# A change to a kernel

A Trainium2 kernel in raw Bass. Each change is traced through the code before it is run; then its result is given, and at the end why.

## The inputs

From the reference program:

~~~python
D_MODEL = 1024
BATCH = 1
SEQ = 256
DEPTH = 2
N_MIXERS = 2
SSM_GROUP = 16
SSM_GROUPS = D_MODEL // SSM_GROUP
SSM_STATE = 64
DT_MIN = 1e-3
DT_MAX = 1e-1
SSM_C_STD = 0.5
SB_HEADS = 16
SB_HEAD_DIM = D_MODEL // SB_HEADS
Q_BLOCK = 128
FFN_HIDDEN = -(-8 * D_MODEL // (3 * 256)) * 256
DEEPNORM_ALPHA = (2 * DEPTH) ** 0.25
DEEPNORM_BETA = (8 * DEPTH) ** -0.25
LN_EPS = 1e-5
N_SSM_LAYERS = (DEPTH + 1) // 2
N_SB_LAYERS = DEPTH // 2
ATT_HEADS = 8
ATT_KV_HEADS = 2
ATT_HEAD_DIM = 64
ATT_GROUP = ATT_HEADS // ATT_KV_HEADS
WINDOW = 128
ATT_BLOCK = 128
ROPE_DIM = ATT_HEAD_DIM // 4
ROPE_THETA = 500000.0
M_HEADS = 4
M_QK_DIM = 64
M_V_DIM = 128
M_CHUNK = 64
D_FF = 4 * D_MODEL
EPS = 1e-6
ATT_Q_W = ATT_HEADS * ATT_HEAD_DIM
ATT_KV_W = ATT_KV_HEADS * ATT_HEAD_DIM
M_QK_W = M_HEADS * M_QK_DIM
M_V_W = M_HEADS * M_V_DIM
IN_WIDTHS = (ATT_Q_W, ATT_KV_W, ATT_KV_W, M_QK_W, M_QK_W, M_V_W, M_V_W, 2 * M_HEADS, 2 * D_MODEL)
D_IN = sum(IN_WIDTHS)
def setup_inputs(seed=0):
    out = dict(first_inputs(seed))
    for name, value in second_inputs(seed + 1).items():
        if name != "x":
            out[name + "_2"] = value
    return out
def setup_inputs(seed=0):
    import zlib
    import numpy as np
    out = dict(_drawn_inputs(seed))
    spreads = {}
    factors = {'ssm_a_re': 8.0,
     'norm_mix_2': 2.983,
     'att_q_norm_2': 8.0,
     'att_k_norm_2': 8.0,
     'att_sinks_2': 5.766,
     'm_head_norm_2': 6.953}
    for name, (base, spread) in spreads.items():
        noise = np.random.default_rng([zlib.crc32(name.encode()), seed]).standard_normal(out[name].shape)
        drawn = base * np.exp(spread * noise) if base else spread * noise
        out[name] = __import__('jax').numpy.asarray(drawn.astype(out[name].dtype))
    for name, factor in factors.items():
        out[name] = (out[name] * factor).astype(out[name].dtype)
    return out
~~~

## The kernel

This version passes the check below. Parts that the changes do not touch are left out, as marked.

~~~python
from contextlib import ExitStack
import numpy as np
import concourse.bass as bass
from concourse import mybir
F32 = mybir.dt.float32
F32R = mybir.dt.float32r
I32 = mybir.dt.int32
ACT = mybir.ActivationFunctionType
ALU = mybir.AluOpType
AX = mybir.AxisListType.X
LN_EXP = "natural_log_exp_and_others"
P = 128
T = 256
D = 1024
KT = D // P
FFN = 2816
FF = 4096
ALPHA = 4.0 ** 0.25
LN_EPS, RMS_EPS = 1e-5, 1e-6
RING = 3
CH = 2048
HALF = CH // 2
SG, SH, SP, SL = 64, 16, 64, 8
SC = T // SL
SB_HEADS, HD = 16, 64
# ... lines 26 to 33 left out
CONST = {}
# ... lines 35 to 39 left out
def constants():
# ... lines 41 to 59 left out
    half = rd // 2
# ... lines 61 to 64 left out
    for b in (0, HD):
        for f in range(half):
            rot[b + half + f, b + f] = -1.0
            rot[b + f, b + half + f] = 1.0
        cos[b:b + half], cos[b + half:b + rd] = np.cos(ang), np.cos(ang)
        sin[b:b + half], sin[b + half:b + rd] = np.sin(ang), np.sin(ang)
# ... lines 71 to 83 left out
    put("sgn", sgn)
    return c
class Count:
    def __init__(self):
        self.n = 0
    def one(self):
        self.n += 1
# ... lines 91 to 100 stand in the diff
        return lambda i: [v[:, :, bass.ds(i * 256 + col, 256)]]
    def pair(m, gate):
        v = m.rearrange("(k p) (two n) -> two p k n", p=P, two=2)
        return lambda i: [v[1 - gate, :, :, bass.ds(i * P, P)], v[gate, :, :, bass.ds(i * P, P)]]
    def kt2(m):
        v = m.rearrange("(c k p) n -> p c k n", k=2, p=P)
        return lambda i: [v[:, bass.ds(i, 1), :, :]]
    def branch(a, m):
        va = a.rearrange("(k p) n -> p k n", p=P)
        vm = m.rearrange("(k p) n -> p k n", p=P)
        return lambda i: [(va, vm)[i % 2][:, :, 512 * (i // 2):512 * (i // 2) + 512]]
# ... lines 112 to 124 stand in the diff
               Gemm(f"o{l}", 2, "kt8", "sig_o", kt8(win, 1792), x=4 + 2 * l),
               Gemm(f"gates{l}", 8, "kt8", "sig_g", kt8(win, IN_QKVO + IN_IF), x=4 + 2 * l, layer=l),
# ... lines 127 to 133 stand in the diff
    for g in gs:
        g.c0, g.bank0 = c, bank
        g.gated0, g.act0, g.relu0, g.resid0 = cnt["gated"], cnt["act"], cnt["relu"], cnt["resid"]
        g.in_hid = prev_hid0 if prev else 0
        if g.evac in ("copy", "sig_o", "sig_g"):
            cnt["act"] += g.n
        elif g.evac == "gated":
            cnt["gated"] += g.n
        elif g.evac == "relu2":
            cnt["relu"] += g.n
        elif g.evac == "resid":
            cnt["resid"] += 4
        before = cnt["hid"]
# ... lines 147 to 153 stand in the diff
        if g.name.startswith("gates"):
            cnt["hid"] += 8
        prev_hid0, prev = before, g
        g.run0 = 0
        c += g.n
        if g.shape == "kt8":
            bank += g.n
# ... lines 161 to 164 left out
def stack(nc, w, out):
    gemms, n_chunks = plan(w)
    G = {g.name: g for g in gemms}
    ctx = ExitStack()
    with ctx:
# ... lines 170 to 174 left out
        for name, size in [("const", 4 * N_CONST), ("vec", 512), ("misc", 3072), ("raw", 4 * CH * RING),
                           ("wh", 4 * CH * RING), ("wl", 4 * CH * RING), ("res", 8192), ("xh", 8192), ("xl", 8192),
# ... lines 177 to 187 left out
        res = sb("res", [P, KT, T], "res")
        x_hi = sb("x_hi", [P, KT, T], "xh", 0, F32R)
        x_lo = sb("x_lo", [P, KT, T], "xl", 0, F32R)
        hid_hi = sb("hid_hi", [P, 32, T], "hh", 0, F32R)
        hid_lo = sb("hid_lo", [P, 32, T], "hl", 0, F32R)
        xn = sb("xn", [P, KT, T], "xc")
        sqr = sb("sqr", [P, 2, 512], "sq")
        gate_sb = sb("gate_sb", [P, RING, 512], "sg")
        prod = sb("prod", [P, 512], "zt")
        rstd = sb("rstd", [P, T], "rstd")
        vec_rows = sb("vec_rows", [108, P], "misc")
        vec = sb("vec", [P, 108], "vec")
        PS = ctx.enter_context(nc.psum_tensor("PS", [P, 8, 512], F32))
        acc = PS[:, 4:8, :]
        def C(name, rows=P):
            a, n = CONST[name]
            return const[0:rows, a:a + n]
        def column(kind, l, k):
            first = {"ln_mix_g": 0, "ln_mix_b": 16, "ln_ffn_g": 32, "ln_ffn_b": 48, "norm_mix": 64,
                     "norm_ffn": 80}
            if kind in first:
                c = first[kind] + 8 * l + k
            else:
                c = {"head": 96 + 4 * l + k, "q_norm": 104 + l, "k_norm": 106 + l}[kind]
            return vec[:, c:c + 1]
        ident = C("ident")
        a_count, v_count = Count(), Count()
        sems = {}
        def S(name):
            if name not in sems:
                sems[name] = ctx.enter_context(nc.semaphore(name))
            return sems[name]
        raw_ready = [S(f"raw_ready{s}") for s in range(RING)]
        act_step, dve_step = S("act_step"), S("dve_step")
        hi_done, lo_dve, lo_pool = S("hi_done"), S("lo_dve"), S("lo_pool")
        chunk_done = S("chunk_done")
        sig_done, z_done = S("sig_done"), S("z_done")
        act_done, relu_done, u_done = S("act_done"), S("relu_done"), S("u_done")
# ... lines 226 to 232 stand in the diff
            mid = max(n - head - tail, 0)
            turns = mid // RING
            if turns >= 2:
                with eng.Fori(0, turns) as t:
                    for k in range(RING):
                        body(t * RING + (head + k), (head + k) % RING, t + (head + k) // RING)
                start = head + turns * RING
            else:
                start = head
            for i in range(start, n):
                body(i, i % RING, i // RING)
        def load_chunk(eng, g, idx, k):
            j = g.c0 + idx
            s = (g.c0 + k) % RING
            if not isinstance(j, int) or j >= RING:
# ... lines 248 to 250 left out
            if g.shape == "kt2":
                src = srcs[0].rearrange("p c k n -> p (c k) n")
                parts = [src[:, 0:1, :], src[:, 1:2, :]]
                dst = raw[s][:, :].rearrange("p (k n) -> p k n", k=2)
                dsts = [dst[:, 0:1, :], dst[:, 1:2, :]]
            elif g.evac == "gated":
                parts = srcs
                dst = raw[s][:, :].rearrange("p (k m n) -> p m k n", k=8, m=2)
                dsts = [dst[:, 0], dst[:, 1]]
            else:
                kt = 8 if g.shape == "kt8" else 4
                parts = [srcs[0][:, 0:kt // 2, :], srcs[0][:, kt // 2:kt, :]]
                dst = raw[s][:, :].rearrange("p (k n) -> p k n", k=kt)
# ... lines 264 to 266 left out
        def split_hi(act, c, k, turn):
            s = (c + k) % RING
            act.wait_ge(raw_ready[s], turn * 32 + ((c + k) // RING + 1) * 32)
            nc.scalar.activation(w_hi[s][:, :], raw[s][:, :], ACT.Copy).then_inc(hi_done, 1)
        def split_lo(eng, c, idx, k, half, done):
# ... lines 272 to 275 left out
            e.tensor_tensor(w_lo[s][:, cols], raw[s][:, cols], w_hi[s][:, cols].bitcast(F32),
                              ALU.subtract).then_inc(done, 1)
        def base_of(g):
            return {"gated": (z_done, g.gated0), "relu2": (relu_done, g.relu0), "resid": (resid_done, g.resid0),
                    }.get(g.evac, (act_done, g.act0))
        def gemm_head(g):
            return 3 if base_of(g)[1] == 0 else 1
        def gemm_tensor(pe, g, only=None):
            drained, first = base_of(g)
            def three(dst, lhs_hi, lhs_lo, r_hi, r_lo, start, stop):
                nc.tensor.matmul(dst, lhs_hi, r_hi, start=start, stop=False, skip_group_check=True)
                nc.tensor.matmul(dst, lhs_hi, r_lo, start=False, stop=False, skip_group_check=True)
                return nc.tensor.matmul(dst, lhs_lo, r_hi, start=False, stop=stop, skip_group_check=True)
            def body(idx, k, turn):
                s = (g.c0 + k) % RING
                head = isinstance(idx, int)
                pe.wait_ge(lo_dve, idx + (g.c0 + 1))
                pe.wait_ge(lo_pool, idx + (g.c0 + 1))
                if g.shape == "kt8":
                    bank = (g.bank0 + k) % RING
                    if g.evac == "sig_g":
                        pe.wait_ge(drained, idx + first)
                    elif not head or idx + g.run0 >= RING:
# ... lines 299 to 333 stand in the diff
                    lo = w_lo[s][:, :].rearrange("p (k m n) -> p k m n", k=2, m=8)
                    for kt in range(2):
                        a = hid_hi[:, bass.ds(idx * 2 + kt, 1), :].rearrange("p a t -> p (a t)")
                        b = hid_lo[:, bass.ds(idx * 2 + kt, 1), :].rearrange("p a t -> p (a t)")
                        for m in range(8):
# ... lines 339 to 344 stand in the diff
                return
            chunk_loop(pe, g.n, gemm_head(g) if g.shape == "kt8" else (4 if g.shape == "kt4" else 1),
                       1 if g.shape == "kt2" else 0, body)
        def gemm_scalar(act, g):
            def body(idx, k, turn):
                bank = (g.bank0 + k) % RING
                act.wait_ge(chunk_done, idx + (g.c0 + 1))
                if g.evac == "gated":
                    nc.scalar.activation(gate_sb[:, k, 0:T], PS[:, bank, T:2 * T], g.func).then_inc(sig_done, 1)
                elif g.evac == "relu2":
                    if not isinstance(idx, int) or g.relu0 + idx >= RING:
                        act.wait_ge(u_done, idx + (g.relu0 - 2))
                    nc.scalar.activation(gate_sb[:, k, :], PS[:, bank, :], ACT.Relu).then_inc(relu_done, 1)
                elif g.evac == "copy":
                    nc.scalar.activation(proj(g, idx), PS[:, bank, :], ACT.Copy, scale=g.scale).then_inc(act_done, 1)
                elif g.evac == "sig_o":
                    nc.scalar.activation(sig_o[:, bass.ds(idx * 2, 2), :].rearrange("p a t -> p (a t)"),
                                         PS[:, bank, :], ACT.Sigmoid).then_inc(act_done, 1)
                if not isinstance(idx, int) or g.c0 + idx + RING < n_chunks:
                    split_hi(act, g.c0 + RING, k, turn)
            chunk_loop(act, g.n, 3 if g.evac == "relu2" and g.relu0 == 0 else 0,
                       RING if g.c0 + g.n == n_chunks else 0, body)
        def gates_drain(act, g, idx):
            act.wait_ge(chunk_done, g.c0 + idx + 1)
            nc.scalar.activation(sig_g[:, 2 * idx:2 * idx + 2, :].rearrange("p a t -> p (a t)"), PS[:, 0, :],
                                 ACT.Copy).then_inc(act_done, 1)
# ... lines 371 to 374 left out
        def gates_sigmoid(act, g):
            act.wait_ge(act_done, g.act0 + g.n)
            for t in (0, 8, 4, 12):
                v = sig_g[:, t:t + 4, :].rearrange("p a t -> p (a t)")
                nc.scalar.activation(v, v, ACT.Sigmoid).then_inc(sigg_done, 1)
        def gemm_vector(dve, g):
            def body(idx, k, turn):
                bank = (g.bank0 + k) % RING
                if g.evac == "gated":
                    n = idx + (g.gated0 + 1)
                    dve.wait_ge(sig_done, n)
                    if not isinstance(idx, int) or n > 1:
                        dve.wait_ge(hid_done, idx + g.hid0)
                    hi = hid_hi[:, bass.ds(idx, 1), :].rearrange("p a t -> p (a t)")
                    lo = hid_lo[:, bass.ds(idx, 1), :].rearrange("p a t -> p (a t)")
                    nc.vector.tensor_tensor(prod[:, 0:T], PS[:, bank, 0:T], gate_sb[:, k, 0:T],
                                            ALU.mult).then_inc(z_done, 1)
                    dve.wait_ge(z_done, n)
                    nc.vector.tensor_copy(hi, prod[:, 0:T]).then_inc(gated_hi, 1)
                    dve.wait_ge(gated_hi, n)
                    nc.vector.tensor_tensor(lo, prod[:, 0:T], hi.bitcast(F32), ALU.subtract).then_inc(hid_done, 1)
                elif g.evac == "relu2":
                    n = idx + (g.relu0 + 1)
                    dve.wait_ge(relu_done, n)
                    dve.wait_ge(hid_done, idx + g.hid0)
                    hi = hid_hi[:, bass.ds(idx * 2, 2), :].rearrange("p a t -> p (a t)")
                    lo = hid_lo[:, bass.ds(idx * 2, 2), :].rearrange("p a t -> p (a t)")
                    nc.vector.tensor_tensor(prod[:, :], gate_sb[:, k, :], gate_sb[:, k, :],
                                            ALU.mult).then_inc(u_done, 1)
                    dve.wait_ge(u_done, n)
                    nc.vector.tensor_copy(hi, prod[:, :]).then_inc(relu_hi, 1)
                    dve.wait_ge(relu_hi, n)
# ... lines 407 to 412 stand in the diff
                elif g.evac == "mix" and idx % 2 == 1:
                    mix_vector(dve, g, idx // 2)
                if not isinstance(idx, int) or g.c0 + idx + RING < n_chunks:
                    if g.shape == "kt2" and isinstance(idx, int) and idx == g.n - 1:
                        sum_resid(dve, g)
                    split_lo(dve, g.c0 + RING, idx, k, 0, lo_dve)
                elif g.shape == "kt2" and idx == g.n - 1:
                    sum_resid(dve, g)
# ... lines 421 to 460 stand in the diff
        LN_VEC = [("ln_mix_g", "ln_mix_b", 0), ("ln_ffn_g", "ln_ffn_b", 0), ("ln_mix_g", "ln_mix_b", 1),
                  ("ln_ffn_g", "ln_ffn_b", 1)]
        RMS_VEC = [("norm_mix", 0), ("norm_ffn", 0), ("norm_mix", 1), ("norm_ffn", 1)]
        def x_index(n):
            return n + 1 if n < 3 else n
        def res_wait(eng, n, q):
            if n < 4:
                eng.wait_ge(resid_done, 4 * n + q + 1)
            elif n == 4:
                eng.wait_ge(res_normed, 8 * 3 + 2 * q + 2)
            else:
                eng.wait_ge(resid_done, 4 * (n - 1) + q + 1)
        def norm_tensor(pe, n):
            if n < 4:
                for kt in range(KT):
                    if kt % 2 == 0:
                        res_wait(pe, n, kt // 2)
                    last = nc.tensor.matmul(PS[:, 3, 0:T], C("mean_d"), res[:, kt, :], start=kt == 0, stop=kt == KT - 1)
                last.then_inc(mean_ready, 1)
            for kt in range(KT):
                if kt % 2 == 0:
                    pe.wait_ge(sq_done, 4 * n + kt // 2 + 1)
                last = nc.tensor.matmul(PS[:, 4, 0:T], C("mean_d"), sqr[:, kt // 2 % 2, (kt % 2) * T:(kt % 2 + 1) * T],
                                        start=kt == 0, stop=kt == KT - 1)
                if kt == KT - 1:
                    last.then_inc(var_ready, 1)
                elif kt % 2:
                    last.then_inc(sq_used, 1)
        def norm_scalar(act, n):
            nc.scalar.preload_act_table_set(LN_EXP)
            src = xn if n < 4 else res
            for q in range(4):
                if n < 4:
                    act.wait_ge(centred, 4 * n + q + 1)
                else:
                    res_wait(act, n, q)
                if q >= 2:
                    act.wait_ge(sq_used, 3 * n + q - 1)
                nc.scalar.activation(sqr[:, q % 2, :], src[:, 2 * q:2 * q + 2, :].rearrange("p a t -> p (a t)"),
                                     ACT.Square).then_inc(sq_done, 1)
            act.wait_ge(var_ready, n + 1)
            eps = const[:, CONST["sgn"][0] + (2 if n < 4 else 3):][:, 0:1]
            nc.scalar.activation(rstd[:, :], PS[:, 4, 0:T], ACT.Ln, bias=eps).then_inc(act_step, 1)
            a_count.one()
            act.wait_ge(act_step, a_count.n)
            nc.scalar.activation(rstd[:, :], rstd[:, :], ACT.Exp, scale=-0.5).then_inc(rstd_done, 1)
            if n in (0, 2):
# ... lines 508 to 520 stand in the diff
                for q in range(4):
                    nc.vector.tensor_tensor(xn[:, 2 * q:2 * q + 2, :], res[:, 2 * q:2 * q + 2, :],
                                            PS[:, 3, 0:T].unsqueeze(1).to_broadcast([P, 2, T]),
                                            ALU.subtract).then_inc(centred, 1)
# ... lines 525 to 541 stand in the diff
        sb_soft = [sb(f"sb_soft{i}", [P, 2, 384], "sg" if i == 0 else "extra", 0) for i in range(2)]
        sb_nl = [sb(f"sb_nl{i}", [P, 2, 384], "extra", 3072 * (i + 1)) for i in range(2)]
        sb_w = [sb(f"sb_w{i}", [P, 2, 384], "sg" if i == 0 else "sq", 3072 if i == 0 else 0) for i in range(2)]
        vt_ready, vt_done, z_ready, nl_done = S("vt_ready"), S("vt_done"), S("z_ready"), S("nl_done")
        soft_done, cum_ready, w_done, o_ready = S("soft_done"), S("cum_ready"), S("w_done"), S("o_ready")
        sb_hi, sb_raw = S("sb_hi"), S("sb_raw")
        PAIRS = SB_HEADS // 2
        def z_banks(hp):
            return PS[:, 2 * (hp % 2):2 * (hp % 2) + 2, :]
        def sb_tensor(pe):
            pe.wait_ge(act_done, G["v"].act0 + G["v"].n)
            for half in range(2):
                for f in range(8):
                    last = nc.tensor.transpose(PS[:, 4 + 2 * half + f // 4, (f % 4) * P:(f % 4 + 1) * P],
                                               v_feat[:, f, half * P:(half + 1) * P], ident)
# ... lines 557 to 579 left out
            def outputs(hp):
# ... lines 581 to 583 left out
                if hp >= 2:
                    pe.wait_ge(hid_done, G["v"].hid0 + hp - 1)
# ... lines 586 to 601 left out
        def sb_scalar(act):
            nc.scalar.preload_act_table_set(LN_EXP)
            for i in range(4):
                act.wait_ge(vt_ready, i + 1)
                nc.scalar.activation(v_tok[:, i // 2, 512 * (i % 2):512 * (i % 2) + 512], PS[:, 4 + i, :],
                                     ACT.Copy).then_inc(vt_done, 1)
            for it in range(PAIRS + 1):
                if it < PAIRS:
# ... lines 610 to 613 left out
                    nc.scalar.activation(a[:, :, :], z_banks(it)[:, :, 0:384], ACT.Abs).then_inc(act_step, 1)
                    a_count.one()
                    act.wait_ge(act_step, a_count.n)
                    nc.scalar.activation(a[:, :, :], a[:, :, :], ACT.Exp, scale=-1.0).then_inc(act_step, 1)
                    a_count.one()
                    act.wait_ge(act_step, a_count.n)
                    nc.scalar.activation(a[:, :, :], a[:, :, :], ACT.Ln, bias=1.0).then_inc(soft_done, 1)
# ... lines 621 to 626 left out
        def sb_vector(dve):
            keep = C("sb_keep").unsqueeze(1).to_broadcast([P, 2, P])
            for it in range(PAIRS + 2):
                if it < PAIRS:
# ... lines 631 to 634 left out
                    nc.vector.scalar_tensor_tensor(out=nl[:, :, :], in0=z_banks(it)[:, :, 0:384], scalar=0.0,
                                                   in1=sb_soft[it % 2][:, :, :], op0=ALU.max, op1=ALU.add).then_inc(dve_step, 1)
# ... lines 637 to 642 left out
                if it >= 2:
# ... lines 644 to 646 left out
                    nc.vector.tensor_copy(hid_hi[:, hp, :], o).then_inc(sb_hi, 1)
                    dve.wait_ge(sb_hi, hp + 1)
                    nc.vector.tensor_tensor(hid_lo[:, hp, :], o, hid_hi[:, hp, :].bitcast(F32),
                                            ALU.subtract).then_inc(hid_done, 1)
# ... lines 651 to 746 left out
        def s5_tensor(pe):
# ... lines 748 to 774 left out
            pe.wait_ge(xt_done, KT)
# ... lines 776 to 855 left out
        def s5_scalar(act):
# ... lines 857 to 869 left out
            nc.scalar.activation(tab_c[0][:, :, :].rearrange("p g h -> p (g h)").rearrange("p (a b) -> p a b", a=2),
                                 PS[:, 4:6, :], ACT.Identity, scale=sgn[:, 1:2]).then_inc(tabs_done, 1)
            nc.scalar.activation(tab_c[1][:, :, :].rearrange("p g h -> p (g h)").rearrange("p (a b) -> p a b", a=2),
                                 PS[:, 6:8, :], ACT.Copy, scale=-1.0).then_inc(tabs_done, 1)
            act.wait_ge(ld_x, 16)
            for i in range(2):
                nc.scalar.activation(x_group[:, 32 * i:32 * i + 32, :].rearrange("c g (t h) -> c t g h", h=SH),
                                     x_chunk[:, :, 512 * i:512 * i + 512].rearrange("c t (g h) -> c t g h", h=SH),
                                     ACT.Copy).then_inc(grouped, 1)
            for f in range(KT):
                act.wait_ge(xt_ready, f // 2 * 2 + 2)
                nc.scalar.activation(res[:, f, :].rearrange("p (c t) -> p c t", t=SL), by_token(f), ACT.Copy).then_inc(xt_done, 1)
            for i in range(4):
                act.wait_ge(u_ready, i + 1)
                nc.scalar.activation(u_in[:, 16 * i:16 * i + 16, :].rearrange("p g c -> p (g c)"), PS[:, 4 + i, :],
                                     ACT.Copy).then_inc(u_done5, 1)
            act.wait_ge(vec_t, 1)
            nc.scalar.activation(vec[:, :], PS[:, 4, 0:108], ACT.Copy).then_inc(vec_done, 1)
            for b in range(NB):
                for q in range(4):
# ... lines 890 to 893 left out
                    nc.scalar.activation(s_in[:, 4 * q:4 * q + 4, :].rearrange("p g c -> p (g c)"), PS[:, 2 + n % 2, :],
                                         ACT.Copy).then_inc(e_done, 1)
                for q in range(4):
                    n = 4 * b + q
                    act.wait_ge(k_ready, n + 1)
                    nc.scalar.activation(kern[32 * b:32 * b + SH, 4 * q:4 * q + 4, :].rearrange("h g c -> h (g c)"),
                                         PS[0:SH, n % 2, :], ACT.Copy).then_inc(k_done, 1)
# ... lines 901 to 903 left out
            for b in range(2):
                for two in range(2):
                    for ri in range(2):
                        ins = nc.scalar.activation(dv[SP * two:SP * two + SP, ri, b], ds[SP * ri:SP * ri + SP, b, :, two, :],
                                                   ACT.Copy)
            ins.then_inc(din_act, 1)
# ... lines 910 to 912 left out
            nc.scalar.activation(st[0:SP, 0], rn[0:SP, 0], ACT.Copy).then_inc(st_act, 1)
            nc.scalar.activation(st[SP:P, 1], rn[SP:P, 1], ACT.Copy).then_inc(st_act, 1)
            def mixer_out(f):
# ... lines 916 to 921 left out
                nc.scalar.activation(x_hi[:, f, :], gelu[:, f, :], ACT.Copy).then_inc(xh_done, 1)
            for f in range(KT):
                act.wait_ge(y_ready, 2 * f + 1)
                nc.scalar.activation(*y_places(2 * f), ACT.Copy).then_inc(y_act, 1)
# ... lines 926 to 933 left out
        def y_places(q):
            src = y_bank(q).rearrange("c (g t h) -> c g t h", g=4, h=SH)
            dst = y_chunk[:, :, 4 * q * SH:4 * (q + 1) * SH].rearrange("c t (g h) -> c g t h", h=SH)
# ... lines 937 to 942 left out
        def s5_pool(pool):
# ... lines 944 to 951 left out
            for b in range(NB - 1):
# ... lines 953 to 959 left out
                Q.tensor_tensor(lag_b[b][:, :, :, :], lag_b[b][:, :, :, :], tmp_lag[:, :, :, :], ALU.add).then_inc(lag_step, 1)
        def s5_vector(dve):
# ... lines 962 to 976 left out
            V.tensor_scalar(kk, th, float(1 / (2 * np.pi)), magic, ALU.mult, ALU.add).then_inc(dve_step, 1)
            dve.wait_ge(dve_step, v_count.one())
            V.tensor_scalar(kk, kk, -magic, None, ALU.add).then_inc(dve_step, 1)
            dve.wait_ge(dve_step, v_count.one())
            V.scalar_tensor_tensor(out=r, in0=kk, scalar=-two_pi_hi, in1=th, op0=ALU.mult, op1=ALU.add).then_inc(dve_step, 1)
            dve.wait_ge(dve_step, v_count.one())
            V.scalar_tensor_tensor(out=r, in0=kk, scalar=-two_pi_lo, in1=r, op0=ALU.mult, op1=ALU.add).then_inc(dve_step, 1)
# ... lines 984 to 989 left out
            V.tensor_scalar(ca, ar, -1.0, float(np.pi / 2), ALU.mult, ALU.add).then_inc(arg_cos, 1)
# ... lines 991 to 999 left out
            nr, den, t0, t1, cr, ci = (tb[:, i, :] for i in (13, 14, 15, 16, 17, 18))
            cis = tb[:, 19, :]
            lb_im = pow_im[:, 1, :]
            V.tensor_scalar(nr, pow_re[:, 1, :], -1.0, None, ALU.add).then_inc(dve_step, 1)
# ... lines 1004 to 1006 left out
            V.tensor_tensor(t0, li, li, ALU.mult).then_inc(dve_step, 1)
            dve.wait_ge(dve_step, v_count.one())
            V.tensor_tensor(den, den, t0, ALU.add).then_inc(dve_step, 1)
# ... lines 1010 to 1012 left out
            V.tensor_tensor(t0, nr, lr, ALU.mult).then_inc(dve_step, 1)
# ... lines 1014 to 1016 left out
            V.tensor_tensor(t0, t0, t1, ALU.add).then_inc(dve_step, 1)
            dve.wait_ge(dve_step, v_count.one())
            V.tensor_tensor(cr, t0, den, ALU.mult).then_inc(dve_step, 1)
            dve.wait_ge(dve_step, v_count.one())
            V.tensor_tensor(t0, lb_im, lr, ALU.mult).then_inc(dve_step, 1)
# ... lines 1022 to 1024 left out
            V.tensor_tensor(t0, t0, t1, ALU.subtract).then_inc(dve_step, 1)
            dve.wait_ge(dve_step, v_count.one())
            V.tensor_tensor(ci, t0, den, ALU.mult).then_inc(dve_step, 1)
# ... lines 1028 to 1032 left out
            for lo, n in ((1, 1), (1, 2), (1, 4)):
                top = lo + n - 1
                src = slice(1, n + 1)
                dst = slice(top + 1, top + n + 1)
# ... lines 1037 to 1044 left out
                V.tensor_tensor(pow_re[:, dst, :], ta, tb2, ALU.subtract).then_inc(dve_step, 1)
# ... lines 1046 to 1050 left out
                V.tensor_tensor(pow_im[:, dst, :], ta, tb2, ALU.add).then_inc(dve_step, 1)
# ... lines 1052 to 1076 left out
            V.tensor_tensor(tab_b[0][:, :, :], tmp_b[0][:, :, :], tmp_b[1][:, :, :], ALU.add).then_inc(tabb_done, 1)
# ... lines 1078 to 1082 left out
            V.tensor_tensor(tab_b[1][:, :, :], tmp_b[0][:, :, :], tmp_b[1][:, :, :], ALU.subtract).then_inc(tabb_done, 1)
# ... lines 1084 to 1086 left out
            for b in range(NB):
# ... lines 1088 to 1096 left out
                V.tensor_tensor(so, so, tv, ALU.add).then_inc(sout_done, 1)
# ... lines 1098 to 1107 left out
            V.tensor_tensor(last_lag, last_lag, tv, ALU.add).then_inc(lag_last, 1)
# ... lines 1109 to 1112 left out
            for b in range(2, 4):
                for two in range(2):
                    for ri in range(2):
                        ins = V.tensor_copy(dv[SP * two:SP * two + SP, ri, b], ds[SP * ri:SP * ri + SP, b, :, two, :])
            ins.then_inc(din_dve, 1)
# ... lines 1118 to 1120 left out
            def advance(c):
# ... lines 1122 to 1124 left out
                V.tensor_tensor(scan_r[:, :, :], scan_q[:, :, 0, :], scan_q[:, :, 1, :], ALU.add).then_inc(scan_s, 1)
                dve.wait_ge(scan_s, c + 1)
                V.tensor_tensor(run[:, bass.ds(c + 1, 1), :, :].rearrange("p a r g -> p (a r) g"), scan_r[:, :, :],
                                d_in[:, bass.ds(c, 1), :, :].rearrange("p a r g -> p (a r) g"),
                                ALU.add).then_inc(scan_n, 1)
# ... lines 1130 to 1145 left out
            for f in range(KT):
                dve.wait_ge(xh_done, f + 1)
                V.tensor_tensor(x_lo[:, f, :], gelu[:, f, :], x_hi[:, f, :].bitcast(F32), ALU.subtract).then_inc(xl_done, 1)
# ... lines 1149 to 1196 left out
        def hyb_tensor(pe, l):
            g = G[f"gates{l}"]
            hid0 = g.hid0
            MMr = dict(skip_group_check=True)
            pe.wait_ge(act_done, g.act0)
# ... lines 1202 to 1262 left out
            def outputs(p):
                pe.wait_ge(pt_done, AP_ * l + p + 1)
                if p >= 1:
                    pe.wait_ge(hid_done, hid0 + p)
# ... lines 1267 to 1334 left out
        def hyb_scalar(act, l):
            g = G[f"gates{l}"]
            nc.scalar.preload_act_table_set(LN_EXP)
            act.wait_ge(act_done, g.act0)
            if l == 0:
                act.wait_ge(vec_done, 1)
                for i in range(2):
                    nc.scalar.activation(q_gain[:, i:i + 1], column("q_norm", i, 0), ACT.Copy,
                                         scale=HD ** -0.5).then_inc(gain_done, 1)
            nc.scalar.activation(qk_buf[:, :, :], ztile[:, 0:5, :], ACT.Square).then_inc(qsq_done, 1)
            act.wait_ge(gi_done, l + 1)
            nc.scalar.activation(nlf_t[:, :, :], gate_if[:, :, MH:2 * MH], ACT.Abs).then_inc(act_step, 1)
            a_count.one()
            act.wait_ge(act_step, a_count.n)
            nc.scalar.activation(nlf_t[:, :, :], nlf_t[:, :, :], ACT.Exp, scale=-1.0).then_inc(act_step, 1)
            a_count.one()
            act.wait_ge(act_step, a_count.n)
            nc.scalar.activation(nlf_t[:, :, :], nlf_t[:, :, :], ACT.Ln, bias=1.0).then_inc(soft_f, 1)
            act.wait_ge(vtm_ready, l + 1)
            nc.scalar.activation(va_tok[:, :, :].rearrange("p t d -> p (t d)"), PS[:, 1, 0:T], ACT.Copy).then_inc(va_done, 1)
            for t in range(2):
                nc.scalar.activation(vm_tok[:, t, :], PS[:, 2 + t, :], ACT.Copy).then_inc(va_done, 1)
            eps = const[:, CONST["sgn"][0] + 3:CONST["sgn"][0] + 4]
            act.wait_ge(qss_ready, l + 1)
            flat = qk_buf[:, :, :].rearrange("p a t -> p (a t)")
            nc.scalar.activation(flat[:, 0:1024].rearrange("p (a b) -> p a b", a=2), PS[:, 4:6, :], ACT.Ln, bias=eps).then_inc(act_step, 1)
            a_count.one()
            nc.scalar.activation(flat[:, 1024:1280], PS[:, 6, 0:T], ACT.Ln, bias=eps).then_inc(act_step, 1)
            a_count.one()
            act.wait_ge(act_step, a_count.n)
            nc.scalar.activation(flat, flat, ACT.Exp, scale=-0.5).then_inc(qrs_done, 1)
# ... lines 1366 to 1368 left out
            for it in range(AP_ + 1):
                if it < AP_:
                    n = AP_ * l + it
                    act.wait_ge(mx_done, n + 1)
                    for hd in range(2):
                        for blk in range(2):
                            cols = slice(0, P) if blk == 0 else slice(P, 384)
                            nc.scalar.activation(a_prob[it % 2][:, hd, cols], PS[:, 4 + 2 * (it % 2) + hd, cols], ACT.Exp,
                                                 bias=neg_m[:, it, hd, blk:blk + 1],
# ... lines 1378 to 1381 left out
                if it >= 1:
# ... lines 1383 to 1386 left out
                    nc.scalar.activation(a_probT[:, :, :], PS[:, 2:4, 0:384], ACT.Copy).then_inc(pt_done, 1)
                if 1 <= it < AP_:
                    gates_hi(act, g, it + 1)
            def bounds(h):
# ... lines 1391 to 1396 left out
                nc.scalar.activation(m_exp[h % 2][:, 0:T], d[:, 0:T], ACT.Exp, bias=a_col[:, 0, h:h + 1]).then_inc(x_done, 1)
                nc.scalar.activation(m_exp[h % 2][:, T:384], d[:, T:384], ACT.Exp, bias=a_col[:, 1, h:h + 1]).then_inc(x_done, 1)
# ... lines 1399 to 1402 left out
            for h in range(MH):
# ... lines 1404 to 1413 left out
                if h >= 1:
                    act.wait_ge(hid_done, g.hid0 + 4 + h)
                nc.scalar.activation(m_rs[:, :], PS[:, 1, 0:T], ACT.Ln, bias=eps).then_inc(act_step, 1)
                a_count.one()
                act.wait_ge(act_step, a_count.n)
                nc.scalar.activation(m_rs[:, :], m_rs[:, :], ACT.Exp, scale=-0.5).then_inc(hrs_done, 1)
# ... lines 1420 to 1422 left out
        def hyb_vector(dve, l):
# ... lines 1424 to 1428 left out
            V.tensor_tensor(gate_if[:, :, :], PS[:, 7, 0:2 * IN_IF].rearrange("p (t f) -> p t f", t=2),
                            gate_bias[:, IN_IF * l:IN_IF * l + IN_IF].unsqueeze(1).to_broadcast([P, 2, IN_IF]),
                            ALU.add).then_inc(gi_done, 1)
# ... lines 1432 to 1435 left out
            V.tensor_tensor(nlf[:, :, :], nlf[:, :, :], nlf_t[:, :, :], ALU.add).then_inc(nlf_done, 1)
# ... lines 1437 to 1444 left out
            V.tensor_tensor(qk_rot[:, :, :], ztile[:, 0:5, :], C("cos").unsqueeze(1).to_broadcast([P, 5, T]), ALU.mult).then_inc(dve_step, 1)
# ... lines 1446 to 1452 left out
            V.tensor_tensor(qk_buf[:, 4, :], PS[:, 6, 0:T], C("sin"), ALU.mult).then_inc(dve_step, 1)
            dve.wait_ge(dve_step, v_count.one())
            V.tensor_tensor(qk_rot[:, :, :], qk_rot[:, :, :], qk_buf[:, :, :], ALU.add).then_inc(dve_step, 1)
# ... lines 1456 to 1475 left out
            def normalise(p):
# ... lines 1477 to 1483 left out
                for hd in range(2):
                    for blk in range(2):
                        pr = a_prob[p % 2][:, hd, 0:P] if blk == 0 else a_prob[p % 2][:, hd, P:384]
                        ins = V.tensor_scalar(pr, pr, p_inv[:, p, hd, blk:blk + 1], None, ALU.mult)
# ... lines 1488 to 1545 left out
                V.scalar_tensor_tensor(out=m_out[:, :], in0=hm_raw[:, h % 2, :], scalar=column("head", l, h),
                                       in1=m_rs[:, :], op0=ALU.mult, op1=ALU.mult).then_inc(dve_step, 1)
# ... lines 1548 to 1665 left out
~~~

## The check

Each version is built for the chip and then run in the instruction-level simulator with its race detector on. The run must end, and the outputs must be finite and agree with the reference within bounds. A version can fail by a data race, a semaphore race, a deadlock, NaN or inf, wrong values, a read of memory that it has not written, or a refusal by the build. The simulator fills memory that was never written with NaN and refuses most reads of bytes that still belong to an earlier tile.

## Change 1, to the kernel above

~~~diff
--- before.py
+++ after.py
@@ -91,10 +91,11 @@
         return self.n
 class Gemm:
     def __init__(self, name, n, shape, evac, src, x=None, func=None, alpha=None, per=None, scale=None, layer=None,
-                 half=False):
+                 half=False, normed=0, order=0):
         self.name, self.n, self.shape, self.evac, self.src = name, n, shape, evac, src
         self.x, self.func, self.alpha, self.per = x, func, alpha, per
         self.scale, self.layer, self.half = scale, layer, half
+        self.normed, self.order = normed, order
 def plan(w):
     def kt8(m, col=0):
         v = m.rearrange("(k p) n -> p k n", p=P)
@@ -112,13 +113,13 @@
     gs = [Gemm("glu", 8, "kt8", "gated", pair(w["ssm_w_glu"][0], 1), x=0, func=ACT.Sigmoid),
           Gemm("ssm_out", 4, "kt8", "resid", kt8(w["ssm_w_out"][0]), alpha=ALPHA),
           Gemm("gu0", 22, "kt8", "gated", pair(w["ffn_w_gu"][0], 0), x=1, func=ACT.Silu),
-          Gemm("down0", 11, "kt2", "resid", kt2(w["ffn_w_down"][0]), alpha=ALPHA, per=1),
+          Gemm("down0", 11, "kt2", "resid", kt2(w["ffn_w_down"][0]), alpha=ALPHA, per=1, normed=KT),
           Gemm("q", 4, "kt8", "copy", kt8(w["sb_w_qkv"][0]), x=2, scale=HD ** -0.5),
           Gemm("k", 4, "kt8", "copy", kt8(w["sb_w_qkv"][0], D), x=2, scale=1.0),
           Gemm("v", 4, "kt8", "copy", kt8(w["sb_w_qkv"][0], 2 * D), x=2, scale=1.0),
-          Gemm("sb_out", 4, "kt8", "resid", kt8(w["sb_w_o"][0]), alpha=ALPHA),
+          Gemm("sb_out", 4, "kt8", "resid", kt8(w["sb_w_o"][0]), alpha=ALPHA, normed=2 * KT),
           Gemm("gu1", 22, "kt8", "gated", pair(w["ffn_w_gu"][1], 0), x=3, func=ACT.Silu),
-          Gemm("down1", 11, "kt2", "resid", kt2(w["ffn_w_down"][1]), alpha=ALPHA, per=1)]
+          Gemm("down1", 11, "kt2", "resid", kt2(w["ffn_w_down"][1]), alpha=ALPHA, per=1, normed=3 * KT, order=1)]
     for l in range(2):
         win = w["w_in_2"][l]
         gs += [Gemm(f"in{l}", 7, "kt8", "copy", kt8(win), x=4 + 2 * l, scale=1.0),
@@ -127,7 +128,7 @@
                Gemm(f"mix{l}", 4, "kt4", "mix", branch(w["w_att_branch_2"][l], w["w_m_branch_2"][l]), layer=l),
                Gemm(f"out{l}", 4, "kt8", "resid", kt8(w["w_out_2"][l]), alpha=1.0, half=True),
                Gemm(f"ff1_{l}", 16, "kt8", "relu2", kt8(w["w_ff1_2"][l]), x=5 + 2 * l),
-               Gemm(f"ff2_{l}", 16, "kt2", "resid", kt2(w["w_ff2_2"][l]), alpha=1.0, per=2)]
+               Gemm(f"ff2_{l}", 16, "kt2", "resid", kt2(w["w_ff2_2"][l]), alpha=1.0, per=2, order=2 + l)]
     c = bank = 0
     cnt = {"gated": 0, "act": 0, "relu": 0, "resid": 0, "hid": 0, "seq": 0}
     prev = None
@@ -147,7 +148,7 @@
         if g.evac in ("gated", "relu2"):
             cnt["hid"] += g.n
         elif g.evac == "mix":
-            cnt["hid"] += 2
+            cnt["hid"] += 4
         g.hid0 = before
         if g.name == "v":
             cnt["hid"] += 8
@@ -226,7 +227,7 @@
         resid_done, mix_done = S("resid_done"), S("mix_done")
         gated_hi, relu_hi, hid_done = S("gated_hi"), S("relu_hi"), S("hid_done")
         xh_done, xl_done = S("xh_done"), S("xl_done")
-        sigg_done = S("sigg_done")
+        sigg_done, mix_ready, acc_done = S("sigg_done"), S("mix_ready"), S("acc_done")
         def chunk_loop(eng, n, head, tail, body):
             for i in range(min(head, n)):
                 body(i, i % RING, i // RING)
@@ -299,35 +300,42 @@
                         pe.wait_ge(drained, idx + (first - 2))
                     if g.evac == "sig_g":
                         bank = 0
+                    elif g.half:
+                        bank += 4
                     hi = w_hi[s][:, :].rearrange("p (k m n) -> p k m n", k=8, m=2)
                     lo = w_lo[s][:, :].rearrange("p (k m n) -> p k m n", k=8, m=2)
-                    for m in range(2):
-                        for kt in range(KT):
-                            if head and idx == 0 and m == 0:
-                                if g.x is not None:
-                                    pe.wait_ge(xl_done, KT * g.x + kt + 1)
-                                else:
-                                    pe.wait_ge(hid_done, g.in_hid + (kt // 4 if g.half else kt) + 1)
+                    first_chunk = head and idx == 0
+                    order = [(kt, m) for kt in range(KT) for m in range(2)] if first_chunk else [
+                        (kt, m) for m in range(2) for kt in range(KT)]
+                    for kt, m in order:
+                        if first_chunk and m == 0:
                             if g.x is not None:
-                                a, b = x_hi[:, kt, :], x_lo[:, kt, :]
+                                pe.wait_ge(xl_done, KT * g.x + kt + 1)
                             else:
-                                t0 = 8 if g.half else 0
-                                a, b = hid_hi[:, t0 + kt, :], hid_lo[:, t0 + kt, :]
-                            last = three(PS[:, bank, m * T:(m + 1) * T], hi[:, kt, m, :], lo[:, kt, m, :], a, b,
-                                         kt == 0, kt == KT - 1)
+                                pe.wait_ge(hid_done, g.in_hid + (kt // 2 if g.half else kt) + 1)
+                        if g.x is not None:
+                            a, b = x_hi[:, kt, :], x_lo[:, kt, :]
+                        else:
+                            t0 = 8 if g.half else 0
+                            a, b = hid_hi[:, t0 + kt, :], hid_lo[:, t0 + kt, :]
+                        last = three(PS[:, bank, m * T:(m + 1) * T], hi[:, kt, m, :], lo[:, kt, m, :], a, b,
+                                     kt == 0 and m == 0, kt == KT - 1)
                 elif g.shape == "kt4":
                     which, half = idx % 2, idx // 2
-                    if half:
-                        pe.wait_ge(mix_done, 4 * g.layer + 2)
+                    if half and which == 0:
+                        pe.wait_ge(hid_done, g.in_hid + 8)
+                        pe.wait_ge(act_done, G[f"gates{g.layer}"].act0 + G[f"gates{g.layer}"].n)
                     hi = w_hi[s][:, :].rearrange("p (k m n) -> p k m n", k=4, m=4)
                     lo = w_lo[s][:, :].rearrange("p (k m n) -> p k m n", k=4, m=4)
                     for m in range(4):
                         for kt in range(4):
                             if m == 0 and half == 0:
                                 pe.wait_ge(hid_done, g.in_hid + 4 * which + kt + 1)
-                            dst = acc[:, 2 * which + m // 2, (m % 2) * T:(m % 2 + 1) * T]
+                            dst = PS[:, mix_bank(half, which, m // 2), (m % 2) * T:(m % 2 + 1) * T]
                             last = three(dst, hi[:, kt, m, :], lo[:, kt, m, :], hid_hi[:, 4 * which + kt, :],
-                                         hid_lo[:, 4 * which + kt, :], kt == 0, kt == 3)
+                                         hid_lo[:, 4 * which + kt, :], kt == 0 and m % 2 == 0, kt == 3)
+                        if which == 1 and m == 1:
+                            last.then_inc(mix_ready, 1)
                 else:
                     pe.wait_ge(hid_done, idx * 2 + (g.in_hid + 2) if g.per == 1 else idx + (g.in_hid + 1))
                     hi = w_hi[s][:, :].rearrange("p (k m n) -> p k m n", k=2, m=8)
@@ -339,6 +347,8 @@
                             last = three(acc[:, m // 2, (m % 2) * T:(m % 2 + 1) * T], hi[:, kt, m, :], lo[:, kt, m, :],
                                          a, b, head and idx == 0 and kt == 0 and m % 2 == 0,
                                          head and idx == g.n - 1 and kt == 1)
+                            if head and idx == g.n - 1 and kt == 1 and m in (1, 3, 5):
+                                last.then_inc(acc_done, 1)
                 last.then_inc(chunk_done, 1)
             if only is not None:
                 body(only, only % RING, only // RING)
@@ -407,6 +417,10 @@
                     nc.vector.tensor_tensor(lo, prod[:, :], hi.bitcast(F32), ALU.subtract).then_inc(hid_done, 1)
                 elif g.evac == "resid" and g.shape == "kt8":
                     dve.wait_ge(chunk_done, idx + (g.c0 + 1))
+                    if isinstance(idx, int) and idx == 0 and g.normed:
+                        dve.wait_ge(res_normed, g.normed)
+                    if g.half:
+                        bank += 4
                     r = res[:, bass.ds(idx * 2, 2), :].rearrange("p a t -> p (a t)")
                     nc.vector.scalar_tensor_tensor(out=r, in0=r, scalar=g.alpha, in1=PS[:, bank, :], op0=ALU.mult,
                                                    op1=ALU.add).then_inc(resid_done, 1)
@@ -421,40 +435,41 @@
             chunk_loop(dve, g.n, 4 if g.shape == "kt4" else 0,
                        RING if g.c0 + g.n == n_chunks else (1 if g.shape == "kt2" else 0), body)
         def sum_resid(dve, g):
-            dve.wait_ge(chunk_done, g.c0 + g.n)
+            if g.normed:
+                dve.wait_ge(res_normed, g.normed)
             for q in range(4):
+                if q < 3:
+                    dve.wait_ge(acc_done, 3 * g.order + q + 1)
+                else:
+                    dve.wait_ge(chunk_done, g.c0 + g.n)
                 r = res[:, 2 * q:2 * q + 2, :].rearrange("p a t -> p (a t)")
                 nc.vector.scalar_tensor_tensor(out=r, in0=r, scalar=g.alpha, in1=acc[:, q, :], op0=ALU.mult,
                                                op1=ALU.add).then_inc(resid_done, 1)
+        def mix_bank(half, which, q):
+            return (4 if half == 0 else 0) + 2 * which + q
         def mix_vector(dve, g, half):
             dve.wait_ge(sigg_done, 4 * g.layer + 2 * half + 2)
-            dve.wait_ge(chunk_done, g.c0 + 2 * half + 2)
             for q in range(2):
+                if q == 0:
+                    dve.wait_ge(mix_ready, 2 * g.layer + half + 1)
+                else:
+                    dve.wait_ge(chunk_done, g.c0 + 2 * half + 2)
                 if half or q:
-                    dve.wait_ge(dve_step, v_count.n)
+                    dve.wait_ge(hid_done, g.hid0 + 2 * half + q)
                 t = 4 * half + 2 * q
                 ga = sig_g[:, t:t + 2, :].rearrange("p a t -> p (a t)")
                 gm = sig_g[:, 8 + t:10 + t, :].rearrange("p a t -> p (a t)")
                 hi = hid_hi[:, 8 + t:10 + t, :].rearrange("p a t -> p (a t)")
                 lo = hid_lo[:, 8 + t:10 + t, :].rearrange("p a t -> p (a t)")
-                nc.vector.tensor_tensor(prod[:, :], acc[:, q, :], ga, ALU.mult).then_inc(dve_step, 1)
+                nc.vector.tensor_tensor(prod[:, :], PS[:, mix_bank(half, 0, q), :], ga, ALU.mult).then_inc(dve_step, 1)
                 v_count.one()
-                nc.vector.tensor_tensor(gate_sb[:, 0, :], acc[:, 2 + q, :], gm, ALU.mult).then_inc(dve_step, 1)
-                v_count.one()
-                dve.wait_ge(dve_step, v_count.n)
-                ins = nc.vector.tensor_tensor(prod[:, :], prod[:, :], gate_sb[:, 0, :], ALU.add)
-                ins.then_inc(mix_done, 1)
+                nc.vector.tensor_tensor(gate_sb[:, 0, :], PS[:, mix_bank(half, 1, q), :], gm, ALU.mult).then_inc(dve_step, 1)
+                dve.wait_ge(dve_step, v_count.one())
+                nc.vector.tensor_tensor(prod[:, :], prod[:, :], gate_sb[:, 0, :], ALU.add).then_inc(mix_done, 1)
                 dve.wait_ge(mix_done, 4 * g.layer + 2 * half + q + 1)
                 nc.vector.tensor_copy(hi, prod[:, :]).then_inc(dve_step, 1)
-                v_count.one()
-                dve.wait_ge(dve_step, v_count.n)
-                ins = nc.vector.tensor_tensor(lo, prod[:, :], hi.bitcast(F32), ALU.subtract)
-                if q == 0:
-                    ins.then_inc(dve_step, 1)
-                    v_count.one()
-                else:
-                    ins.then_inc(hid_done, 1)
-                    dve.wait_ge(hid_done, g.hid0 + half + 1)
+                dve.wait_ge(dve_step, v_count.one())
+                nc.vector.tensor_tensor(lo, prod[:, :], hi.bitcast(F32), ALU.subtract).then_inc(hid_done, 1)
         mean_ready, var_ready, rstd_done = S("mean_ready"), S("var_ready"), S("rstd_done")
         centred, sq_done, sq_used = S("centred"), S("sq_done"), S("sq_used")
         scaled, res_normed = S("scaled"), S("res_normed")
@@ -508,13 +523,16 @@
                 nc.scalar.preload_act_table(ACT.Silu)
             for kt in range(KT):
                 act.wait_ge(scaled, KT * n + kt + 1)
-                if n < 4:
+                if n < 3:
+                    nc.scalar.activation(x_hi[:, kt, :], xn[:, kt, :], ACT.Identity, bias=ln_bias(n, kt)).then_inc(xh_done, 1)
+                elif n > 3:
+                    nc.scalar.activation(x_hi[:, kt, :], xn[:, kt, :], ACT.Copy).then_inc(xh_done, 1)
+            if n < 4:
+                for kt in range(KT):
                     nc.scalar.activation(res[:, kt, :], xn[:, kt, :], ACT.Identity,
-                                         bias=column(LN_VEC[n][1], LN_VEC[n][2], kt)).then_inc(res_normed, 1)
-                    if n == 3:
-                        continue
-                    act.wait_ge(res_normed, KT * n + kt + 1)
-                nc.scalar.activation(x_hi[:, kt, :], (res if n < 4 else xn)[:, kt, :], ACT.Copy).then_inc(xh_done, 1)
+                                         bias=ln_bias(n, kt)).then_inc(res_normed, 1)
+        def ln_bias(n, kt):
+            return column(LN_VEC[n][1], LN_VEC[n][2], kt)
         def norm_vector(dve, n):
             if n < 4:
                 dve.wait_ge(mean_ready, n + 1)
@@ -525,17 +543,25 @@
             dve.wait_ge(rstd_done, n + 1)
             if n < 4:
                 dve.wait_ge(centred, 4 * n + 4)
-            for kt in range(KT):
+            def scale(kt):
                 gain = column(LN_VEC[n][0], LN_VEC[n][2], kt) if n < 4 else column(RMS_VEC[n - 4][0], RMS_VEC[n - 4][1], kt)
                 nc.vector.scalar_tensor_tensor(out=xn[:, kt, :], in0=(xn if n < 4 else res)[:, kt, :], scalar=gain,
                                                in1=rstd[:, :], op0=ALU.mult, op1=ALU.mult).then_inc(scaled, 1)
-            if n == 3:
-                return
-            for kt in range(KT):
-                m = KT * x_index(n) + kt + 1
-                dve.wait_ge(xh_done, m)
-                nc.vector.tensor_tensor(x_lo[:, kt, :], (res if n < 4 else xn)[:, kt, :], x_hi[:, kt, :].bitcast(F32),
-                                        ALU.subtract).then_inc(xl_done, 1)
+            def split(kt):
+                dve.wait_ge(scaled, KT * n + kt + 1)
+                dve.wait_ge(xh_done, KT * x_index(n) + kt + 1)
+                hi = x_hi[:, kt, :].bitcast(F32)
+                if n < 4:
+                    nc.vector.scalar_tensor_tensor(out=x_lo[:, kt, :], in0=xn[:, kt, :], scalar=ln_bias(n, kt), in1=hi,
+                                                   op0=ALU.add, op1=ALU.subtract).then_inc(xl_done, 1)
+                else:
+                    nc.vector.tensor_tensor(x_lo[:, kt, :], xn[:, kt, :], hi, ALU.subtract).then_inc(xl_done, 1)
+            ahead = 3
+            for kt in range(KT + ahead):
+                if kt < KT:
+                    scale(kt)
+                if kt >= ahead and n != 3:
+                    split(kt - ahead)
         qkv = sb("qkv", [P, 16, T], "hh", 16 * 4 * T)
         v_feat = sb("v_feat", [P, 8, T], "hl", 16 * 4 * T)
         v_tok = sb("v_tok", [P, 2, D], "hl", 24 * 4 * T)
~~~

### Trace

1. Hunks in order.
 - `Gemm` gains `normed` and `order`; `plan` sets them on the resid GEMMs.
 - `cnt["hid"] += 4` for mix, was 2.
 - New semaphores `mix_ready` and `acc_done`.
 - `gemm_tensor` kt8: `elif g.half: bank += 4`, k-major order on the first chunk, and `start` only at kt 0, m 0.
 - kt4: new waits, banks from `mix_bank`, `mix_ready` on m 1.
 - kt2: `acc_done` on m 1, 3, 5 of the last chunk.
 - `gemm_vector` resid: a `res_normed` wait and `bank += 4` for half.
 - `sum_resid`: waits per bank. `mix_vector`: new banks, waits and increments.
 - `norm_scalar`: x_hi comes from xn plus bias, `res` is written afterwards. `norm_vector`: scale and split interleaved, three tiles apart.

2. Counts of `hid_done` for mix. `mix_vector` runs for half 0 and 1 with q 0 and 1, and each lo subtract now does `.then_inc(hid_done, 1)`: four, equal to `cnt["hid"] += 4`. The wait `g.hid0 + 2 * half + q` asks 1, 2, 3 past hid0, each already posted. The out GEMM waits `kt // 2 + 1`: kt 0, 1 need 1, and kt 6, 7 need 4, matching tiles `8 + t:10 + t`. Consistent.

3. Does one `start` per bank suffice? `first_mm` clears the bits of the whole 2 KiB bank over the written quadrants, by the Trainium skill's PSUM page. The m 1 columns therefore start clear and overwrite on their first write. In k-major order, (0,0) clears, (0,1) overwrites, (1,0) adds. In m-major order m 1 begins after m 0 has finished, with no second clear. The old double start is not needed. This holds for kt4 too, with `m % 2 == 0`.

4. `mix_bank`: half 0 uses 4 to 7, half 1 uses 0 to 3. Can half 1 overwrite gate output in bank 0? The PE waits `act_done` up to gates' act0 + n, the drain count, and `in_hid + 8` for the mixer's last output. `mix_ready` comes once per half, so 2 per layer, and the wait is `2 * g.layer + half + 1`. At that point q 0 reads banks 4 and 6 (half 0) while the PE writes bank 7; q 1 waits `chunk_done`. The banks differ, so this is ordered.

5. `acc_done`: 3 per kt2 GEMM; orders 0, 1, 2, 3 for down0, down1, ff2_0, ff2_1. The tail of 1 keeps the last idx an int, so the increments are emitted. Order 3 ends at 9 + 3 = 12. q 3 uses `chunk_done`. Counts agree.

6. Norm rewrite. Is xn overwritten while ACT still reads it for `res`? The next norm's subtract follows `mean_ready`, then `resid_done`, whose writer waited on `res_normed` 8, 16 or 24. That chain covers the reads. `split(kt)` waits `scaled` and `xh_done` of its own tile; ACT produces x_hi after `scaled` alone, so no cycle forms. For n 3 only `res` is written, and norm 4 waits 24 + 2q + 2 through `res_wait`.

7. Out GEMM, banks in numbers. The kt8 counts before gates: 8 + 4 + 22 + 12 + 4 + 22 = 72, then in0 7, o0 2, gates0 8 give bank0 = 89 for out0. 89 % 3 = 2, so idx 0 to 3 use banks 6, 4, 5, 6 after the +4. For out1: 89 + 4 + 16 + 7 + 2 + 8 = 126, so banks 4, 5, 6, 4. With n 4 and head 1, `turns` is 1, so every idx is an int.

8. Start of out against the mix reads: out0 idx 0 writes bank 6 after `in_hid + 1`, and out1 writes bank 4. q 0 of half 0 read both 4 and 6 before that increment. Later chunks follow idx 0, which waited all four. Safe on entry.

9. Exit from out: what touches banks 4 to 6 next? `norm_tensor` for n 5 and 7 writes `PS[:, 4, 0:T]` with start at kt 0. Its only wait there is `sq_done` at `4 * n + 1`. ACT posts that after `res_wait(act, n, 0)`, which is `resid_done >= 4 * (n - 1) + 1`: 17 for n 5 and 25 for n 7. That proves only out's idx 0 drained. In the old version out drained banks 0 to 2, clear of bank 4.

10. For n 7: out1 idx 3 sits in bank 4 and its DVE read posts `resid_done` 28. The PE's first var matmul into bank 4 needs only 25. Is another chain present?
 - PE idx 3 waited `drained` at 3 + 24 - 2 = 25.
 - PE idx 3 waited `lo_dve` c0 + 4, the split issued in DVE body idx 0 (chunk c0 + 3), before idx 3's drain.
 - ACT's idx 3 body waits `chunk_done`, a PE increment, and the raw slot of chunk c0 + 6. The load's own wait is left out, but freeing that slot concerns chunk c0 + 3, again body idx 0.
 - `sq_used` enters at q 2, after bank 4 was already written.
 None reaches resid 28.

11. For n 5: out0 idx 1 is in bank 4, drained by resid 18, while the var matmul needs 17. Also unordered, though the read happens long before. For n 7 the DVE read starts with `chunk_done`, while ACT first does a 2048-column split and a Square, so values probably survive; the order rests on speed alone. The skill's PSUM page names a TensorE write beside a VectorE read in one bank and quadrant as a collision.

12. Contrast with ff2 before norm 6: q 0 there is acc bank 4 itself, so its `resid_done` q 0 does free bank 4. The half GEMM has no such match. The call order in the last lines is left out, but `norm_tensor` itself holds no wait that covers the drain.

13. Weighing: counts, starts and the norm rewrite hold. The fault is the move of out to banks 4 to 6, beside the variance bank 4: the matmul of norm 5 and of norm 7 is unordered with a DVE drain. A detector of unordered accesses should report a race first at norm 5, where the read is out0 idx 1. Wrong values are unlikely given the timing.

Verdict before the run: it fails with a data race (chance of passing: 14 in 100).

### Result

The version failed with a data race.

~~~text
PsumBankConflict: PSUM bank conflict (core 0): PE WRITE(PS) and the earlier DVE READ(PS) both use PSUM bank 4, partitions 0-31, and nothing orders them: the earlier instruction is DVE instruction #768 and engine PE is only synchronized with DVE instructions through #767.
Prior Instruction I-12007 : DVE TensorScalarPtr wait:S[chunk_done]>=117 out=[dt.float32@res_59_set+512:[[2048, 128], [1, 512]]] in=[dt.float32@res_59_set+512:[[2048, 128], [1, 512]], 1, dt.float32@PS_set+2048:[[4096, 128], [1, 512]]] op0=AluOpType.mult reverse0=False op1=AluOpType.add reverse1=False apply_transpose=False is_tensor_scalar_addr=False is_scalar_tensor_tensor=True is_tensor_tensor_scan=False negate_second_output=False  update:S[resid_done]++1
Current Instruction I-6213 :  PE Matmult wait:S[sq_done]>=21 out=[dt.float32@PS_set+2048:[[4096, 128], [1, 256]]] in=[dt.float32@sqr_65_set:[[1024, 128], [1, 256]], dt.float32@const_49_set+128:[[3336, 128], [1, 128]]] start_tensor_calc=True stop_tensor_calc=False tile_size=(128, 128) tile_position=(0, 0) 
~~~

## Trying a fix

Steps 9 to 11 found it: Matmult `sq_done`>=21 is norm 5's first variance matmul, and DVE #768, `chunk_done`>=117, is out0 idx 1 draining bank 4. PE must wait `resid_done` 20; out1 before norm 7 needs 28. A wait in `norm_tensor` keeps out's banks.

~~~diff
--- before.py
+++ after.py
@@ -493,4 +493,6 @@
                     last = nc.tensor.matmul(PS[:, 3, 0:T], C("mean_d"), res[:, kt, :], start=kt == 0, stop=kt == KT - 1)
                 last.then_inc(mean_ready, 1)
+            if n in (5, 7):
+                pe.wait_ge(resid_done, 4 * n)
             for kt in range(KT):
                 if kt % 2 == 0:
~~~

Sixteen resid increments precede out0 and twenty-four precede out1, so `4 * n` covers all four drains of each. The drains need only out's chunks and their splits, not the squares, so no cycle appears: ACT stops at q 2 for `sq_used` until PE proceeds. The other norms already wait for the bank 4 drain. The remaining risk is a second conflict that this one hid, in left-out mixer lines or in the bank 0 to 3 writes of mix. Chance of passing: 85 in 100.

The patched version passed the check.

The run confirms that the wait removes the reported race; the patched version was not run on a chip. It does not test norm 5 and norm 7 apart. The patch cures the fault, yet adds more order than needed at norm 5: 18 would do where it waits for 20, because out0's idx 2 and 3 use banks 5 and 6. At norm 7, 28 is exact. At norm 5 it therefore keeps the first variance matmuls from overlapping the drains of out0's idx 2 and 3; at norm 7 the drain that it waits for last is the bank 4 drain itself.

## Why change 1 failed

The rule comes from the Trainium skill's PSUM page: a PE write and a DVE access to one bank and quadrant must be ordered. Before the change the out GEMM used banks 0 to 2, clear of the variance matmul's bank.

On a chip the page says overlap raises `PSUM_COLLISION` and corrupts reads. PE's 48 matmuls each for idx 2 and idx 3 make overlap unlikely for this pair; norm 7 is tighter (not run).

The trace in hindsight. The forecast was right. Step 9 decided it, and steps 7 and 11 named the exact pair, with resid 18 against norm 5's wait for 17. Recounts agree: 89 and 126 for bank0, 17 and 25 for the waits, `acc_done` ending at 12. The result settles that no unseen line orders the norm 5 pair. The second site, norm 7 against out1 idx 3, was not reported in the failing version; the patched version covers it with the same wait. Step 13's remark that wrong values are unlikely rests on timing that no run shows.

To carry over. When a GEMM's output moves to other PSUM banks, list the next access to each new bank and quadrant by an engine other than the one that drains it, here a PE write, and check that it is ordered after the drain of the last chunk placed in that bank, not merely after the drain of the GEMM's first chunk.
